# A change to a kernel

A Trainium2 kernel in Tile. Each change is traced through the code before it is run; then its result is given, and at the end why.

## The inputs

From the reference program:

~~~python
D_MODEL = 1024
BATCH = 1
SEQ = 512
DEPTH = 1
DEC_BATCH = 8
DEC_SEQ = 4
PAST_LEN = 4096
PAGE_SIZE = 128
D_MIX = D_MODEL
D_CONV = D_MIX // 2
CONV_W = 3
N_HEADS = 8
HEAD_DIM = (D_MIX - D_CONV) // N_HEADS
N_KV = 2
N_REP = N_HEADS // N_KV
ROT_DIM = HEAD_DIM // 4
ROPE_THETA = 500000.0
N_IDX_HEADS = 8
D_IDX = 64
IDX_ROT = D_IDX // 4
K_TOP = 256
Q_BLOCK = 128
D_FF = 128 * ((8 * D_MODEL // 3 + 127) // 128)
EPS = 1e-6
IN_WIDTHS = (D_CONV, D_CONV, D_CONV, N_HEADS * HEAD_DIM, N_KV * HEAD_DIM, N_KV * HEAD_DIM,
             N_IDX_HEADS * D_IDX, D_IDX, N_IDX_HEADS)
N_IN = sum(IN_WIDTHS)
kernel_name = "hymba_conv_dsa_macaron_step"
_first_inputs = setup_inputs
_narrow_inputs = setup_inputs
~~~

The reference program's inputs, by name, type and shape:

~~~text
x_prompt: float32 [1, 512, 1024]
x_sample: float32 [8, 4, 1024]
cache_k: float32 [1, 320, 128, 2, 64]
cache_v: float32 [1, 320, 128, 2, 64]
cache_idx_k: float32 [1, 320, 128, 64]
cache_conv: float32 [1, 8, 2, 512]
page_table: int32 [8, 32]
ffn1_norm: float32 [1, 1024]
ffn1_w_gate: float32 [1, 1024, 2816]
ffn1_w_up: float32 [1, 1024, 2816]
ffn1_w_down: float32 [1, 2816, 1024]
mix_norm: float32 [1, 1024]
w_in: float32 [1, 1024, 2888]
conv_w: float32 [1, 3, 512]
conv_b: float32 [1, 512]
q_norm: float32 [1, 64]
k_norm: float32 [1, 64]
w_out: float32 [1, 1024, 1024]
ffn2_norm: float32 [1, 1024]
ffn2_w_gate: float32 [1, 1024, 2816]
ffn2_w_up: float32 [1, 1024, 2816]
ffn2_w_down: float32 [1, 2816, 1024]
~~~

## The kernel

This version passes the check below. Parts that the changes do not touch are left out, as marked.

~~~python
from contextlib import ExitStack
import numpy as np
import concourse.bass as bass
from concourse import mybir
F32 = mybir.dt.float32
F32R = mybir.dt.float32r
BF16 = mybir.dt.bfloat16
F16 = mybir.dt.float16
I32 = mybir.dt.int32
AF = mybir.ActivationFunctionType
ALU = mybir.AluOpType
AX = mybir.AxisListType
PSUM = bass.MemoryType.PSUM
D, DFF, NS, NP = 1024, 2816, 32, 512
T = NS + NP
HT = T // 2
KC = D // 128
EPS = 1e-6
BLOCKS = [(0, 8), (8, 16), (16, 22)]
BIG = 1e30
FILL = -1.5e38
TAKEN = -3.0e38
K_P, K_S = 128, 256
NSEG, NEXT = 1024, 32
SCW = NSEG + NEXT
# ... lines 26 to 31 stand in the diff
    p = np.arange(128)
    c = {}
    half = 8
    inv = np.power(np.float32(500000.0), -np.arange(half, dtype=np.float32) * np.float32(2.0 / 16))
    pos = np.zeros((5, 128), np.float32)
    pos[0] = 4096 + p % 4
# ... lines 38 to 43 left out
    bp, jh, b2, rr, t = p // 32, (p // 16) % 2, (p // 8) % 2, (p // 4) % 2, p % 4
    e = np.arange(NEXT)
    eb, es = e // 4, e % 4
    valid = ((jh == 0) & (rr == 0))[:, None] & (eb[None, :] == (2 * bp + b2)[:, None]) & (es[None, :] <= t[:, None])
# ... lines 48 to 54 left out
    spos = (16 * jh + rr)[:, None] + 2 * (col // 128)[None, :] + 32 * (col % 128)[None, :]
    npos = np.concatenate([spos, np.broadcast_to(4096 + es, (128, NEXT))], axis=1)
    selb = np.zeros((128, 4, 128))
    for k in range(4):
        selb[:32, k, :] = (np.arange(32)[:, None] == ((2 * k + q2) * 4 + t2)[None, :])
    c["late"] = np.concatenate([65536 - npos, selb.reshape(128, 512)], axis=1).astype(np.float32)
# ... lines 61 to 63 left out
    b4, tt = p // 32, p % 4
    for s in range(2):
        b = 4 * s + b4
# ... lines 67 to 70 left out
    last = (jh == 1) & (rr == 1)
# ... lines 72 to 80 left out
class Trunk:
    def __init__(self, tc, ins, outs):
        self.tc, self.nc, self.i, self.o = tc, tc.nc, ins, outs
    def wunit(self, name):
        return self.ps.tile([128, 2, 512], F32, name=name, tag="w", bufs=2)
    def sunit(self, name):
        return self.ps.tile([128, 512], F32, name=name, tag="s", bufs=1)
    def funit(self, name):
        return self.ps.tile([128, 512], F32, name=name, tag="f", bufs=2)
    def tunit(self, name):
        return self.ps.tile([128, 512], F32, name=name, tag="t", bufs=1)
    def stream(self, srcs, n, m, split=True):
        nc = self.nc
        st = self.sp.tile([128, n * m], F32, name="wst", tag="wst", bufs=3)
        stv = st.rearrange("p (a b) -> p a b", a=n)
        for dst, src in srcs(stv):
            nc.sync.dma_start(dst, src)
        hi = self.sp.tile([128, n * m], F32R, name="whi", tag="whi", bufs=3)
        lo = self.sp.tile([128, n * m], F32R, name="wlo", tag="wlo", bufs=3)
        nc.scalar.activation(hi, st, AF.Copy)
        nc.vector.tensor_sub(lo, st, hi.bitcast(F32))
        return hi.rearrange("p (a b) -> p a b", a=n), lo.rearrange("p (a b) -> p a b", a=n)
# ... lines 103 to 107 left out
    def wmm(self, unit, parts, act, k0, k1, first=True, last=True):
        wh, wl = parts
        ah, al = act
        for k in range(k0, k1):
            for j, (a, b) in enumerate(((wh, ah), (wh, al), (wl, ah))):
# ... lines 113 to 115 left out
    def fmm(self, name, parts, act, n):
        wh, wl = parts
        ah, al = act
        res = []
        for hf in range(2):
            u = self.funit(name)
            for k in range(n):
                for j, (a, b) in enumerate(((wh, ah), (wh, al), (wl, ah))):
                    self.nc.tensor.matmul(u[:, :HT], a[:, k, :], b[:, k, hf * HT:(hf + 1) * HT],
                                          start=k == 0 and j == 0, stop=k == n - 1 and j == 2)
            yield hf, slice(hf * HT, (hf + 1) * HT), u[:, :HT]
    def split_act(self, c, gcol):
        nc = self.nc
        nc.scalar.activation(self.xh[:, c, :], self.x[:, c, :], AF.Copy, scale=gcol)
        nc.vector.scalar_tensor_tensor(self.xl[:, c, :], self.x[:, c, :], gcol, self.xh[:, c, :].bitcast(F32),
                                       op0=ALU.mult, op1=ALU.subtract)
    def new_act(self, pool=None):
        pool = pool or self.xp
        self.xh = pool.tile([128, KC, T], F32R, name="xh", tag="xh", bufs=1)
        self.xl = pool.tile([128, KC, T], F32R, name="xl", tag="xl", bufs=1)
    def sumsq(self, c):
        nc = self.nc
        if c == 0:
            self.S = self.sm.tile([128, T], F32, name="S", tag="S", bufs=1)
            nc.scalar.activation(self.S, self.x[:, c, :], AF.Square)
        else:
            self.sq = self.sm.tile([128, T], F32, name="sq", tag="sq", bufs=1)
# ... lines 143 to 145 left out
    def ntile(self, i):
        return (0, NS) if i == 0 else (NS + 128 * (i - 1), 128)
    def rms(self, ssq):
        nc = self.nc
        ms = self.sm.tile([128, 5], F32, name="ms", tag="ms", bufs=2)
        nc.vector.memset(ms, 1.0)
        nc.scalar.activation(ms[:NS, 0:1], ssq[:NS, 0:1], AF.Copy, scale=1.0 / D, bias=EPS)
        nc.scalar.activation(ms[:, 1:5], ssq[:, 1:5], AF.Copy, scale=1.0 / D, bias=EPS)
        self.rn = self.sm.tile([128, 5], F32, name="rn", tag="rn", bufs=2)
        nc.gpsimd.tensor_tensor(self.rn, ms, self.mhalf.to_broadcast([128, 5]), op=ALU.pow)
# ... lines 156 to 162 left out
    def spread(self):
        nc = self.nc
        u, v = self.sunit("rb"), self.tunit("rb0")
        for i in range(5):
            r, c0, n = (v, 0, NS) if i == 0 else (u, 128 * (i - 1), 128)
            nc.tensor.transpose(r[:, c0:c0 + n], self.rn[:n, i:i + 1].to_broadcast([n, 128]), self.ident[:n, :n])
        self.R = self.sm.tile([128, T], F32, name="R", tag="R", bufs=1)
        nc.vector.tensor_copy(self.R[:, NS:], u)
        nc.scalar.activation(self.R[:, :NS], v[:, :NS], AF.Copy)
    def ffn(self, wg, wu, wd, done, late=False):
        nc = self.nc
        wdv = wd.rearrange("(f p) n -> p f n", p=128)
        with self.tc.tile_pool(name="ffn", bufs=1) as fp:
            for f0, f1 in BLOCKS:
# ... lines 177 to 179 left out
                for f in range(f0, f1):
                    G = self.wunit("G")
                    self.wmm(G, self.cols(wg, f * 128, 128), (self.xh, self.xl), 0, KC)
                    if f == 0 and late:
                        self.rms_from_S()
                    U = self.wunit("U")
                    up = self.cols(wu, f * 128, 128)
                    if f == 0:
                        cut = 5 if late else 0
                        if cut:
                            self.wmm(U, up, (self.xh, self.xl), 0, cut, last=False)
                        self.spread()
                        R2 = self.R.rearrange("p (a b) -> p a b", a=2)
                        self.wmm(U, up, (self.xh, self.xl), cut, KC, first=not cut)
                    else:
                        self.wmm(U, up, (self.xh, self.xl), 0, KC)
# ... lines 196 to 205 left out
                for c in range(KC):
                    parts = self.stream(lambda stv: [(stv, wdv[:, f0:f1, c * 128:(c + 1) * 128])], nf, 128)
# ... lines 208 to 217 left out
    def begin(self):
# ... lines 219 to 223 left out
        self.ident = main[:, 0:128]; o = 128
# ... lines 225 to 231 left out
        pt = cp.tile([128, 8], I32, name="ptab")
# ... lines 233 to 241 left out
        with tc.tile_pool(name="init", bufs=1) as ip:
            pn = ip.tile([40, 128], F32, name="pn")
            xn = []
            for t in range(5):
                n = NS if t == 0 else 128
                xt = ip.tile([128, D], F32, name=f"xn{t}")
                src = i["x_sample"].rearrange("b t d -> (b t) d") if t == 0 else i["x_prompt"][0, 128 * (t - 1):128 * t, :]
# ... lines 249 to 259 left out
            for t in range(5):
                c0, n = self.ntile(t)
                w = self.wunit("xT").rearrange("p a (b t) -> p (a b) t", b=4)
                for c in range(KC):
                    nc.tensor.transpose(w[:, c, :n], xn[t][:n, c * 128:(c + 1) * 128], self.ident[:n, :n])
                if t < 4:
                    nc.vector.tensor_copy(self.x[:, :, c0:c0 + n], w[:, :, :n])
                    nc.scalar.activation(junk[:n], xn[t][:n], AF.Square, accum_out=ssq[:n, t:t + 1])
                else:
                    nc.vector.tensor_copy(self.x[:, :4, c0:c0 + n], w[:, :4, :n])
                    nc.scalar.activation(self.x[:, 4:, c0:c0 + n], w[:, 4:, :n], AF.Copy)
            for c in range(KC):
                self.split_act(c, self.par[:, c:c + 1])
            nc.scalar.activation(junk, xn[4], AF.Square, accum_out=ssq[:, 4:5])
# ... lines 274 to 281 left out
        nc.gpsimd.tensor_scalar(self.gunit, half[:, :128], WIDE, None, op0=ALU.mult)
        nc.gpsimd.tensor_scalar(self.gpos, half[:, :128], 2.0 * WIDE, None, op0=ALU.mult)
        nc.gpsimd.tensor_scalar(self.gneg, half[:, :128], -WIDE, None, op0=ALU.mult)
# ... lines 285 to 295 left out
        self.ik = cp.tile([128, 4, 8], I32, name="ik")
        base = cp.tile([128, 8], F32, name="pbase")
        nc.gpsimd.tensor_scalar(base, pt, 4.0, sub, op0=ALU.mult, op1=ALU.add)
        for q in range(2):
            nc.gpsimd.tensor_scalar(self.ii[:, q], base, 2.0, float(q), op0=ALU.mult, op1=ALU.add)
        for q in range(4):
            nc.gpsimd.tensor_scalar(self.ik[:, q], base, 4.0, float(q), op0=ALU.mult, op1=ALU.add)
    def nat(self, i, wparts, m):
        c0 = 0 if i == 0 else NS + 128 * (i - 1)
# ... lines 305 to 307 left out
        for hf, (wh, wl) in enumerate(wparts):
            for k in range(nk):
                kk = hf * nk + k
                for a, b in ((self.xh, wh), (self.xh, wl), (self.xl, wh)):
# ... lines 312 to 325 left out
    def qknorm(self, v, n, nh, gain):
        nc = self.nc
        sq = self.np_.tile([128, 4, 64], F32, name="qsq", tag="qsq", bufs=1)
        nc.gpsimd.tensor_tensor(sq[:n, :nh], v, v, op=ALU.mult)
        ms = self.np_.tile([128, 4], F32, name="qms", tag="qms", bufs=2)
        nc.vector.tensor_reduce(ms[:n, :nh], sq[:n, :nh], axis=AX.X, op=ALU.add)
        nc.vector.tensor_scalar(ms[:n, :nh], ms[:n, :nh], 1.0 / 64, EPS, op0=ALU.mult, op1=ALU.add)
        rs = self.np_.tile([128, 4], F32, name="qrs", tag="qrs", bufs=2)
        nc.gpsimd.tensor_tensor(rs[:n, :nh], ms[:n, :nh], self.mhalf[:n].to_broadcast([n, nh]), op=ALU.pow)
        nc.vector.tensor_mul(v, v, rs[:n, :nh][:, :, None].to_broadcast([n, nh, 64]))
        nc.gpsimd.tensor_tensor(v, v, gain[:n][:, None, :].to_broadcast([n, nh, 64]), op=ALU.mult)
# ... lines 337 to 340 left out
    def idx_group(self, g, i, parts):
        nc = self.nc
        n = NS if i == 0 else 128
        c0, _ = self.ntile(i)
        u = self.nat(i, parts, 256 if g < 2 else 72)
        r = self.rn[:n, i:i + 1]
        if g < 2:
            q = self.np_.tile([128, 4, 64], F32, name="nq", tag="nq", bufs=3)
            nc.scalar.activation(q[:n].rearrange("p a b -> p (a b)"), u[:n, :256], AF.Copy, scale=r)
            self.rope(q[:n], i, n, 4)
            if i == 0:
                dup = self.np_.tile([NS, 4, 2, 64], F32, name="dup", tag="dup", bufs=1)
# ... lines 353 to 355 left out
                for h in range(4):
                    nc.tensor.transpose(w[:, h * 32:(h + 1) * 32], dup[:, h].rearrange("p a b -> p (a b)"), self.ident[:NS, :NS])
                for rr in range(2):
                    nc.vector.tensor_copy(self.qbi[64 * rr:64 * rr + 64, :, rr, :, 4 * g:4 * g + 4],
                                          w[64 * rr:64 * rr + 64, :128].rearrange("p (h b t) -> p b t h", h=4, b=8))
            else:
                w = self.sunit("qiT")
                for a in range(2):
                    nc.tensor.transpose(w[:, a * 128:(a + 1) * 128], q[:, 2 * a:2 * a + 2].rearrange("p a b -> p (a b)"), self.ident)
                nc.scalar.activation(self.qiT[:, 2 * g:2 * g + 2, c0 - NS:c0 - NS + 128],
                                     w[:, :256].rearrange("p (a b) -> p a b", a=2), AF.Copy)
        else:
            k = self.np_.tile([128, 2, 64], F32, name="nk", tag="nk", bufs=2)
            nc.scalar.activation(k[:n, 0, :], u[:n, :64], AF.Copy, scale=r)
            nc.vector.tensor_scalar(self.wi[:n, i, :], u[:n, 64:72], r, None, op0=ALU.mult)
# ... lines 371 to 375 left out
            nc.tensor.transpose(w[:, :n], k[:n].rearrange("p a b -> p (a b)"), self.ident[:n, :n])
            if i == 0:
                nc.vector.tensor_copy(self.kix[:64, :], w[:64, :n])
            else:
                nc.vector.tensor_copy(self.kiT[:, c0 - NS:c0 - NS + 128], w[:, :n])
    def qkv_group(self, g, i, parts):
        nc = self.nc
        n = NS if i == 0 else 128
        c0, _ = self.ntile(i)
        u = self.nat(i, parts, 256)
        r = self.rn[:n, i:i + 1]
        q = self.np_.tile([128, 4, 64], F32, name="nq", tag="nq", bufs=3)
        if g < 2:
            nc.scalar.activation(q[:n].rearrange("p (c g) d -> p c g d", c=2),
                                 u[:n, :256].rearrange("p (g c d) -> p c g d", g=2, c=2), AF.Copy, scale=r)
            self.qknorm(q[:n], n, 4, self.gq)
            self.rope(q[:n], i, n, 4)
            w = self.sunit("qT")
            for a in range(2):
                nc.tensor.transpose(w[:, a * 128:a * 128 + n], q[:n, 2 * a:2 * a + 2].rearrange("p a b -> p (a b)"), self.ident[:n, :n])
            nc.scalar.activation(self.qT[:, 2 * g:2 * g + 2, c0:c0 + n],
                                 w[:, :256].rearrange("p (a b) -> p a b", a=2)[:, :, :n], AF.Copy)
        else:
            nc.scalar.activation(q[:n, 0:2].rearrange("p a b -> p (a b)"), u[:n, :128], AF.Copy, scale=r)
            nc.scalar.activation(self.vn[:n, i, :], u[:n, 128:256], AF.Copy, scale=r)
# ... lines 401 to 406 left out
            else:
                sl = slice(128 * (i - 1), 128 * i)
# ... lines 409 to 411 left out
            nc.tensor.transpose(w[:, :n], kf, self.ident[:n, :n])
            nc.vector.tensor_copy(self.kT[:, c0:c0 + n], w[:, :n])
    def gather(self, pool, cache, width, idx, name, tag, bufs):
        t = pool.tile([128, width], F32, name=name, tag=tag, bufs=bufs)
        flat = cache.rearrange("o n p h d -> (o n p h d)") if len(cache.shape) == 5 else cache.rearrange("o n p d -> (o n p d)")
        rows = flat.rearrange("(r w) -> r w", w=width)
        self.nc.gpsimd.indirect_dma_start(out=t, out_offset=None, in_=rows,
                                          in_offset=bass.IndirectOffsetOnAxis(ap=idx, axis=0))
        return t
    def key_transpose(self, kn, name):
        w = self.wunit("KTp")
# ... lines 423 to 434 stand in the diff
            nc.tensor.matmul(u[:, bp * 8:(bp + 1) * 8], selb[:NS, bp * 128:(bp + 1) * 128], self.wi[:NS, 0, :],
                             start=True, stop=True)
        wt = mp.tile([128, 4, 8], F32, name="wt")
        nc.vector.tensor_mul(wt, u[:, :32].rearrange("p (a b) -> p a b", a=4), self.oneh[:, None, :].to_broadcast([128, 4, 8]))
        wc = mp.tile([128, 4], F32, name="wc")
        nc.vector.tensor_reduce(wc, wt, axis=AX.X, op=ALU.add)
        wm = mp.tile([128, 4, 2, 32], F32, name="wm")
        nc.vector.memset(wm, 0.0)
        for bp in range(4):
            for jh in range(2):
                nc.vector.tensor_scalar(wm[:, bp, jh, 16 * jh:16 * jh + 16], self.pat, wc[:, bp:bp + 1], None, op0=ALU.mult)
# ... lines 446 to 448 left out
        for jh in range(2):
            SS = []
            for bp in range(4):
                kts = []
                for b2 in range(2):
                    b = 2 * bp + b2
                    kn = self.gather(self.kvp, self.i["cache_idx_k"], 1024, self.ii[:, jh, b:b + 1], "kn", "kv", KV)
                    kts.append(self.key_transpose(kn, "kt"))
                w = self.wunit("ssc")
                for hf in range(2):
                    for b2 in range(2):
                        nc.tensor.matmul(w[64 * b2:64 * b2 + 64, hf, :], self.qbi[:, 2 * bp + b2].rearrange("p r t h -> p (r t h)"),
                                         kts[b2][:, hf * 512:(hf + 1) * 512], start=True, stop=True)
                S = rp.tile([128, 1024], F32, name="Srel", tag="Srel", bufs=4)
                nc.scalar.activation(S, w.rearrange("p a b -> p (a b)"), AF.Relu)
                SS.append(S)
            for c in range(2):
                u = self.tunit("SC")
# ... lines 467 to 469 left out
                if jh == 0:
                    nc.scalar.activation(dst, u, AF.Copy, scale=IDX_SCALE)
                else:
                    nc.vector.scalar_tensor_tensor(dst, u, IDX_SCALE, dst, op0=ALU.mult, op1=ALU.add)
        sx = mp.tile([128, 4, NEXT], F32, name="sx")
        u = self.wunit("sxp")[:, 0, :]
# ... lines 476 to 479 left out
        nc.scalar.activation(sx, u[:, :4 * NEXT].rearrange("p (a b) -> p a b", a=4), AF.Relu)
        u = self.wunit("sxh")[:, 0, :]
# ... lines 482 to 484 left out
        nc.vector.scalar_tensor_tensor(ext, u[:, :NEXT], IDX_SCALE, self.valid, op0=ALU.mult, op1=ALU.mult)
        nc.vector.tensor_add(ext, ext, self.vfill)
    def sample_select(self, mp):
        nc = self.nc
        sc = self.sc
        junk = mp.tile([128, SCW], BF16, name="sjunk")
        junk2 = mp.tile([128, NACT], BF16, name="sjunk2")
        def vote(src, op, scalar, col, shared=True):
            cnt = mp.tile([128, 1], F16, name="cnt", tag="cnt", bufs=2)
            u = self.tunit("tot")
            d = slice(NACT if shared else 0, SCW)
            nc.tensor.matmul(u[:, 0:1], self.gpos if col is None else self.gunit, self.zero16 if col is None else col,
                             start=True, stop=False)
            with nc.allow_low_precision(reason="counts up to 1056 are exact in float16"):
                if shared:
                    ca = mp.tile([128, 1], F16, name="cnta", tag="cnta", bufs=2)
                    nc.scalar.activation(junk2, src[:, :NACT], AF.Sign, bias=scalar, scale=-1.0, accum_out=ca)
                nc.vector.tensor_scalar(junk[:, d], src[:, d], scalar, None, op0=op, op1=ALU.add, accum_out=cnt)
            if shared:
                nc.tensor.matmul(u[:, 0:1], self.gneg, ca, start=False, stop=False)
            nc.tensor.matmul(u[:, 0:1], self.gpos, cnt, start=False, stop=True)
            return u[:, 0:1]
        def pick(v, lo, hi, name):
# ... lines 508 to 513 stand in the diff
        step = mp.tile([128, 1], I32, name="step")
        nc.vector.tensor_scalar(step, al, 2.0, 1.0, op0=ALU.mult, op1=ALU.add)
        cand = mp.tile([128, 1], F32, name="cand0")
        nc.vector.tensor_scalar(cand.bitcast(I32), al, 1 << 30, None, op0=ALU.bitwise_xor)
        for bit in range(31):
            v = vote(sc, ALU.is_ge, cand, self.cshared)
            pair = mp.tile([128, 2], F32, name="pair", tag="pair", bufs=2)
            nc.vector.tensor_tensor(pair.bitcast(I32), self.flips[:, bit], cand.bitcast(I32).to_broadcast([128, 2]), op=ALU.bitwise_xor)
            cand = pick(v, pair[:, 0:1], pair[:, 1:2], "cand")
        up = mp.tile([128, 1], F32, name="up")
        nc.vector.tensor_tensor(up.bitcast(I32), cand.bitcast(I32), step, op=ALU.add)
        v = vote(sc, ALU.is_ge, up, self.calone, shared=False)
        thr = pick(v, cand, up, "thr")
# ... lines 527 to 534 stand in the diff
        for bit in range(12, -1, -1):
            v = vote(ev, ALU.is_gt, g, col)
            down = float(max(1, (1 << bit) >> 1))
            pair = mp.tile([128, 2], F32, name="pair", tag="pair", bufs=2)
            nc.vector.tensor_scalar(pair[:, 0:1], g, -down, None, op0=ALU.add)
            nc.vector.tensor_scalar(pair[:, 1:2], g, float(1 << bit) - down, None, op0=ALU.add)
            g = pick(v, pair[:, 0:1], pair[:, 1:2], "g")
        le = junk
        nc.vector.tensor_scalar(le, sc, thr, -BIG, op0=ALU.is_le, op1=ALU.mult)
        nc.vector.scalar_tensor_tensor(self.bias, ev, g, le, op0=ALU.is_le, op1=ALU.mult)
    def nat_a(self, A):
        for g in (2, 0, 1):
# ... lines 547 to 552 stand in the diff
            if g < 2:
                pieces = [(0, C_Q + 128 * g, 128), (128, C_Q + 256 + 128 * g, 128)]
            else:
                pieces = [(0, C_K, 256)]
# ... lines 557 to 562 stand in the diff
    def prompt_scores(self, pool):
        nc = self.nc
        for j in range(1, 4):
            N = 128 * (j + 1)
            W = self.pw[j]
            q0 = 128 * j
            for hp in range(4):
                w = self.wunit("isc")
# ... lines 571 to 594 stand in the diff
        w_in = self.i["w_in"][0]
        st = pool.tile([128, 4, 18], F32, name="cst")
        ccT = pool.tile([128, 4, 8, 2], F32, name="ccTs")
        act = (self.xh, self.xl)
        for c in range(4):
            ue = pool.tile([128, 2 + NP], F32, name="ue", tag="ue", bufs=1)
            us = pool.tile([128, 8, 6], F32, name="us", tag="us", bufs=1)
# ... lines 602 to 605 left out
            yield
            if c == 0:
# ... lines 608 to 610 left out
                for k in range(4):
                    nc.tensor.transpose(u[:, k * 16:(k + 1) * 16], cc[:, k * 128:(k + 1) * 128], self.ident[:16, :16])
# ... lines 613 to 615 left out
            for hf, hs, w in self.fmm("hc", self.cols(w_in, 1024 + c * 128, 128), act, KC):
                if hf == 0:
                    nc.vector.tensor_mul(us[:, :, 2:6], w[:, :NS].rearrange("p (b t) -> p b t", b=8),
                                         gc[:, :NS].rearrange("p (b t) -> p b t", b=8))
                    nc.vector.tensor_mul(ue[:, 2:2 + HT - NS], w[:, NS:], gc[:, NS:HT])
                else:
                    nc.vector.tensor_mul(ue[:, 2 + HT - NS:], w, gc[:, HT:])
            yield
            y = self.y[:, c, :]
            yp, ys = y[:, NS:], y[:, :NS].rearrange("p (b t) -> p b t", b=8)
# ... lines 626 to 628 left out
            nc.vector.tensor_scalar(yp, ue[:, 0:NP], wj(0), bcol, op0=ALU.mult, op1=ALU.add)
            nc.vector.tensor_scalar(ys, us[:, :, 0:4], wj(0), bcol, op0=ALU.mult, op1=ALU.add)
            for j in (1, 2):
                nc.vector.scalar_tensor_tensor(yp, ue[:, j:j + NP], wj(j), yp, op0=ALU.mult, op1=ALU.add)
                nc.vector.scalar_tensor_tensor(ys, us[:, :, j:j + 4], wj(j), ys, op0=ALU.mult, op1=ALU.add)
            nc.vector.tensor_mul(y, y, self.R)
            nc.gpsimd.tensor_copy(st[:, c, 0:2], ue[:, NP:NP + 2])
            nc.gpsimd.tensor_copy(st[:, c, 2:18].rearrange("p (b j) -> p b j", b=8), us[:, :, 4:6])
            for hf, hs, w in self.fmm("gb", self.cols(w_in, c * 128, 128), act, KC):
                nc.vector.tensor_mul(y[:, hs], w, y[:, hs])
            yield
        u = self.funit("cstT")
        for c in range(4):
            nc.tensor.transpose(u[:18, c * 128:(c + 1) * 128], st[:, c, :], self.ident)
        so = pool.tile([18, 512], F32, name="cso", tag="cc", bufs=1)
        nc.scalar.activation(so, u[:18, :], AF.Copy)
        nc.sync.dma_start(self.o["conv_prompt"].rearrange("o b j c -> (o b j) c"), so[0:2, :])
# ... lines 646 to 661 stand in the diff
            self.nc.tensor.matmul(w[:, rr, :], self.sel[:, st, q // 2, rr, :],
                                  self.bias[:, 512 * (q % 2):512 * (q % 2) + 512], start=alone, stop=True)
# ... lines 664 to 688 stand in the diff
                             self.kT[:, :NS], start=True, stop=False)
        nc.tensor.matmul(u[:, :NEXT], self.sel[:, st, 0, 0, :], self.bias[:, NSEG:], start=False, stop=True)
        nc.vector.tensor_scalar(Lx, u[:, :NEXT], 0.125, None, op0=ALU.mult, op1=ALU.max, accum_out=mx[:, 4:5])
        nm = ap.tile([128, 1], F32, name="nm", tag="nm", bufs=2)
        nc.vector.tensor_reduce(nm, mx, axis=AX.X, op=ALU.max, negate=True)
        sums = ap.tile([128, 5], F32, name="sums", tag="sums", bufs=2)
        for q in range(4):
            nc.scalar.activation(L[q], L[q], AF.Exp, bias=nm, accum_out=sums[:, q:q + 1])
        nc.scalar.activation(Lx, Lx, AF.Exp, bias=nm, accum_out=sums[:, 4:5])
# ... lines 698 to 704 stand in the diff
        nc.vector.tensor_copy(px, u[:NEXT, 0, :128])
# ... lines 706 to 771 stand in the diff
        act = act or (self.xh, self.xl)
        act = [a[:, 4 * part:4 * part + 4] for a in act]
        for c in range(KC):
            cs = slice(c * 128, (c + 1) * 128)
            def srcs(stv):
                if part == 0:
                    return [(stv, wv[0:512, cs].rearrange("(k p) n -> p k n", p=128))]
                return [(stv[64 * g:64 * g + 64], wv[512 + 256 * g:768 + 256 * g, cs].rearrange("(k p) n -> p k n", p=64))
                        for g in range(2)]
            parts = self.stream(srcs, 4, 128)
# ... lines 782 to 787 stand in the diff
        self.spread()
        A = [([(0, C_QI, 256)], 256), ([(0, C_QI + 256, 256)], 256), ([(0, C_KI, 72)], 72)]
        with tc.tile_pool(name="mid", bufs=1) as mp, tc.tile_pool(name="kvp", bufs=1) as self.kvp, ExitStack() as right:
            self.qT = mp.tile([128, 4, T], F32, name="qTs")
            self.kT = mp.tile([128, T], F32, name="kTs")
            self.vn = mp.tile([128, 5, 128], F32, name="vn")
            self.pw = {j: mp.tile([128, 128 * (j + 1)], F32, name=f"pw{j}") for j in range(1, 4)}
# ... lines 795 to 801 stand in the diff
                        tc.tile_pool(name="nat", bufs=1) as self.np_:
                    self.sc = sp.tile([128, SCW], F32, name="sc")
                    self.qiT = sb.tile([128, 4, NP], F32, name="qiTs")
                    self.kiT = sb.tile([128, NP], F32, name="kiTs")
                    self.wi = sb.tile([128, 5, 8], F32, name="wi")
                    self.wis = sb.tile([128, 5, 8], F32, name="wis")
                    self.qbi = sp.tile([128, 8, 2, 4, 8], F32, name="qbi")
                    self.kix = sp.tile([128, NS], F32, name="kix")
                    nc.gpsimd.memset(self.qbi, 0.0)
                    nc.gpsimd.memset(self.kix, 0.0)
                    for g in (2, 0, 1):
                        self.idx_group(g, 0, self.load_half(*A[g]))
                    with tc.tile_pool(name="srel", bufs=1, side="right") as rp:
# ... lines 815 to 845 stand in the diff
            self.new_act(self.xp2)
            def done(c):
                self.sumsq(c)
                self.split_act(c, self.par[:, 16 + c:17 + c])
            for c, _ in enumerate(self.w_out(1, act)):
                done(c)
    def run(self):
        tc, nc = self.tc, self.nc
        with ExitStack() as es:
            self.late_es = es
            self.cp = es.enter_context(tc.tile_pool(name="cp", bufs=1))
            self.xp = es.enter_context(tc.tile_pool(name="xp", bufs=1))
            self.sm = es.enter_context(tc.tile_pool(name="sm", bufs=1))
            self.sp = es.enter_context(tc.tile_pool(name="sp", bufs=1))
            self.ps = es.enter_context(tc.tile_pool(name="ps", bufs=1, space=PSUM))
# ... lines 861 to 869 left out
            with tc.tile_pool(name="yo", bufs=1) as yp:
                yn = yp.tile([128, 4, D], F32, name="yn")
                ys = yp.tile([NS, D], F32, name="ys")
                def done2(c):
                    w, v = self.funit("yT"), self.sunit("yS")
                    for t in range(1, 5):
                        c0, _ = self.ntile(t)
                        nc.tensor.transpose(w[:, 128 * (t - 1):128 * t], self.x[:, c, c0:c0 + 128], self.ident)
                    nc.tensor.transpose(v[:NS, :128], self.x[:, c, :NS], self.ident)
                    cs = slice(c * 128, (c + 1) * 128)
                    nc.scalar.activation(yn[:, :, cs], w.rearrange("p (a b) -> p a b", a=4), AF.Copy)
                    nc.vector.tensor_copy(ys[:, cs], v[:NS, :128])
                    if c in (3, 5, 6, 7):
                        h = slice({3: 0, 5: 4, 6: 6, 7: 7}[c] * 128, (c + 1) * 128)
# ... lines 884 to 886 left out
_INS = ["x_prompt", "x_sample", "cache_k", "cache_v", "cache_idx_k", "cache_conv", "page_table",
        "ffn1_norm", "ffn1_w_gate", "ffn1_w_up", "ffn1_w_down", "mix_norm", "w_in", "conv_w", "conv_b",
        "q_norm", "k_norm", "w_out", "ffn2_norm", "ffn2_w_gate", "ffn2_w_up", "ffn2_w_down"]
# ... lines 890 to 893 left out
def kernel(**inputs):
# ... lines 895 to 909 left out
    return tuple(r.results[0]["out_" + n] for n, _ in _OUTS)
~~~

## The check

Each version is built for the chip and then run in the instruction-level simulator with its race detector on. The run must end, and the outputs must be finite and agree with the reference within bounds. A version can fail by a data race, a semaphore race, a deadlock, NaN or inf, wrong values, a read of memory that it has not written, or a refusal by the build. The simulator fills memory that was never written with NaN and refuses most reads of bytes that still belong to an earlier tile. Tile gives a tile its slot at its first write; tiles of one tag take their slots in the order in which the code first writes them, while other ready work may be reordered; a deadlock over slots is found when the kernel is built.

## Change 1, to the kernel above

~~~diff
--- before.py
+++ after.py
@@ -26,6 +26,10 @@
 NACT = 512
 WIDE = 2.0 ** 112
 KV = 4
+PB = 6
+FIRST = "ABKI"
+SECOND = "D" + "sccsccspccspccspccspccC"
+THIRD = "SpwpwpwpwpwpwpwpwPW"
 C_Q, C_K, C_QI, C_KI = 1536, 2048, 2304, 2816
 IDX_SCALE = float(np.float32(64 ** -0.5 * 8 ** -0.5))
 def host_consts():
@@ -423,12 +427,13 @@
         wf = w.rearrange("p a b -> p (a b)")
         for r in range(8):
             self.nc.tensor.transpose(wf[:, r * 128:(r + 1) * 128], kn[:, r * 128:(r + 1) * 128], self.ident)
-        kt = self.ktp.tile([128, 1024], F32, name=name, tag="KT", bufs=4)
+        kt = self.ktp.tile([128, 1024], F32, name=name, tag="KT", bufs=3)
         self.nc.scalar.activation(kt, wf, AF.Copy)
         return kt
     def sample_scores(self, mp, rp):
         nc = self.nc
         selb = rp.tile([128, 512], F32, name="selb", tag="Srel", bufs=4)
+        nc.gpsimd.tensor_copy(selb[:, 0:1], self.rn[:, 0:1])
         nc.scalar.dma_start(selb, self.i["c_late"][:, SCW:])
         u = self.sunit("wsel")
         for bp in range(4):
@@ -508,6 +513,9 @@
             r = mp.tile([128, 1], F32, name=name, tag=name, bufs=2)
             nc.vector.tensor_scalar(r, v, lo, hi, op0=ALU.max, op1=ALU.min)
             return r
+        ev = mp.tile([128, SCW], F32, name="ev")
+        nc.gpsimd.tensor_copy(ev[:, 0:1], self.rn[:, 0:1])
+        nc.scalar.dma_start(ev, self.i["c_late"][:, :SCW])
         v = vote(sc, ALU.is_ge, 0.0, self.calone, shared=False)
         al = mp.tile([128, 1], I32, name="al0")
         nc.vector.tensor_scalar(al, v, 0.0, -1.0, op0=ALU.is_lt, op1=ALU.mult)
@@ -527,8 +535,6 @@
         v = vote(sc, ALU.is_gt, thr, None, shared=False)
         col = mp.tile([128, 1], F16, name="ncol")
         nc.vector.scalar_tensor_tensor(col, v, 0.25 / WIDE, self.cshared, op0=ALU.mult, op1=ALU.add)
-        ev = mp.tile([128, SCW], F32, name="ev")
-        nc.scalar.dma_start(ev, self.i["c_late"][:, :SCW])
         nc.vector.scalar_tensor_tensor(ev, sc, thr, ev, op0=ALU.is_equal, op1=ALU.mult)
         g = mp.tile([128, 1], F32, name="g0")
         nc.vector.memset(g, 65536.5 - 4096.0)
@@ -547,6 +553,7 @@
             parts = self.load_half(*A[g])
             for t in range(1, 5):
                 self.idx_group(g, t, parts)
+                yield
         self.nc.vector.tensor_scalar(self.wis[:, 1:5], self.wi[:, 1:5], IDX_SCALE, None, op0=ALU.mult)
     def nat_b(self):
         for g in range(3):
@@ -557,6 +564,7 @@
             parts = self.load_half(pieces, 256)
             for t in range(5):
                 self.qkv_group(g, t, parts)
+                yield
         for g in range(2):
             self.nc.vector.tensor_copy(self.qbd[64 * g:64 * g + 64, :, g].rearrange("p b c t -> p c b t"),
                                        self.qT[64 * g:64 * g + 64, :, :NS].rearrange("p c (b t) -> p c b t", b=8))
@@ -571,24 +579,27 @@
                 for s in range(2):
                     nc.tensor.matmul(w[:, s, :N], self.qiT[64 * s:64 * s + 64, hp, q0:q0 + 128], self.kiT[64 * s:64 * s + 64, :N],
                                      start=True, stop=True)
+                t = pool.tile([128, 2, 512], F32, name="rel", tag="rel", bufs=1)
+                nc.scalar.activation(t[:, :, :N], w[:, :, :N], AF.Relu)
                 for s in range(2):
                     h = 2 * hp + s
-                    t = pool.tile([128, 512], F32, name="rel", tag="rel", bufs=2)[:, :N]
-                    nc.scalar.activation(t, w[:, s, :N], AF.Relu)
                     wcol = self.wis[:, j + 1, h:h + 1]
                     if h == 0:
-                        nc.vector.tensor_scalar(W, t, wcol, None, op0=ALU.mult)
+                        nc.vector.tensor_scalar(W, t[:, s, :N], wcol, None, op0=ALU.mult)
                     else:
-                        nc.vector.scalar_tensor_tensor(W, t, wcol, W, op0=ALU.mult, op1=ALU.add)
+                        nc.vector.scalar_tensor_tensor(W, t[:, s, :N], wcol, W, op0=ALU.mult, op1=ALU.add)
             nc.vector.tensor_add(W[:, q0:], W[:, q0:], self.tri)
-    def prompt_select(self, j, pool):
-        nc = self.nc
-        W = self.pw[j]
-        for r in range(K_P // 8):
-            m8 = pool.tile([128, 8], F32, name="m8", tag="m8", bufs=2)
-            nc.vector.max(m8, W)
-            nc.vector.match_replace(W, m8, W, TAKEN)
-        nc.vector.tensor_scalar(W, W, -2.0e38, -BIG, op0=ALU.is_gt, op1=ALU.mult)
+            yield
+    def prompt_select(self, pool):
+        nc = self.nc
+        for j in range(1, 4):
+            W = self.pw[j]
+            for r in range(K_P // 8):
+                m8 = pool.tile([128, 8], F32, name="m8", tag="m8", bufs=2)
+                nc.vector.max(m8, W)
+                nc.vector.match_replace(W, m8, W, TAKEN)
+            nc.vector.tensor_scalar(W, W, -2.0e38, -BIG, op0=ALU.is_gt, op1=ALU.mult)
+            yield
     def conv(self, pool):
         nc = self.nc
         par = self.par
@@ -646,16 +657,15 @@
         nc.sync.dma_start(self.o["conv_sample"].rearrange("o b j c -> (o b j) c"), so[2:18, :])
     def qk(self, st, q, more):
         nc = self.nc
-        kts = []
+        w = None
         for b4 in range(4):
             b = 4 * st + b4
             kn = self.gather(self.kvp, self.i["cache_k"], 1024, self.ik[:, q, b:b + 1], "ckn", "kv", KV)
-            kts.append(self.key_transpose(kn, "KT").rearrange("p (a r b) -> p r a b", r=2, b=128))
-        w = self.wunit("lg")
-        for rr in range(2):
-            for b4 in range(4):
+            kt = self.key_transpose(kn, "KT").rearrange("p (a r b) -> p r a b", r=2, b=128)
+            w = w or self.wunit("lg")
+            for rr in range(2):
                 nc.tensor.matmul(w[32 * b4:32 * b4 + 32, rr, :], self.qbd[:, 4 * st + b4].rearrange("p g c t -> p (g c t)"),
-                                 kts[b4][:, rr], start=True, stop=not more)
+                                 kt[:, rr], start=True, stop=not more)
         return w
     def qk_bias(self, st, q, w, alone):
         for rr in range(2):
@@ -664,25 +674,14 @@
     def new_logits(self):
         return [self.rp.tile([128, 1024], F32, name=f"L{q}", tag=f"L{q}", bufs=1) for q in range(4)]
     def raw_logits(self, st):
-        L = self.new_logits()
+        self.L = {0: self.new_logits()}
         for q in range(4):
             w = self.qk(st, q, False)
-            self.nc.scalar.activation(L[q], w.rearrange("p a b -> p (a b)"), AF.Copy)
-        return L
-    def sample_attend(self, st, ap, L):
-        nc = self.nc
-        raw = L is not None
-        L = L or self.new_logits()
+            self.nc.scalar.activation(self.L[0][q], w.rearrange("p a b -> p (a b)"), AF.Copy)
+            yield
+    def logits_end(self, st, L, mx, ap):
+        nc = self.nc
         Lx = ap.tile([128, NEXT], F32, name="Lx", tag="Lx", bufs=2)
-        mx = ap.tile([128, 5], F32, name="mx", tag="mx", bufs=2)
-        for q in range(4):
-            w = self.wunit("lgb") if raw else self.qk(st, q, True)
-            self.qk_bias(st, q, w, raw)
-            wf = w.rearrange("p a b -> p (a b)")
-            if raw:
-                nc.vector.tensor_tensor_reduce(L[q], wf, L[q], 0.125, -3.0e38, op0=ALU.add, op1=ALU.max, accum_out=mx[:, q:q + 1])
-            else:
-                nc.vector.tensor_scalar(L[q], wf, 0.125, None, op0=ALU.mult, op1=ALU.max, accum_out=mx[:, q:q + 1])
         u = self.wunit("lgx")[:, 0, :]
         for b4 in range(4):
             nc.tensor.matmul(u[32 * b4:32 * b4 + 32, :NEXT], self.qbd[:, 4 * st + b4].rearrange("p g c t -> p (g c t)"),
@@ -698,7 +697,9 @@
         rs = ap.tile([128, 1], F32, name="rs", tag="rs", bufs=2)
         nc.vector.tensor_reduce(rs, sums, axis=AX.X, op=ALU.add)
         nc.vector.reciprocal(rs, rs)
-        O = self.tunit("O")
+        return Lx, rs
+    def pv_new(self, Lx, O, ap):
+        nc = self.nc
         u = self.wunit("PxT")
         nc.tensor.transpose(u[:NEXT, 0, :128], Lx, self.ident)
         px = ap.tile([NEXT, 128], F32, name="px", tag="px", bufs=1)
@@ -706,66 +707,111 @@
         for b4 in range(4):
             nc.tensor.matmul(O[32 * b4:32 * b4 + 32, :128], px[:, 32 * b4:32 * b4 + 32], self.vn[:NS, 0, :],
                              start=True, stop=False)
-        for q in range(4):
-            vs = [self.gather(self.kvp, self.i["cache_v"], 1024, self.ik[:, q, 4 * st + b4:4 * st + b4 + 1], "cvn", "kv", KV)
-                  for b4 in range(4)]
-            w = self.wunit("PT")
-            wf = w.rearrange("p a b -> p (a b)")
-            for c in range(8):
-                nc.tensor.transpose(wf[:, c * 128:(c + 1) * 128], L[q][:, c * 128:(c + 1) * 128], self.ident)
-            pt = ap.tile([128, 8, 128], F32, name="PTs", tag="PTs", bufs=2)
-            nc.scalar.activation(pt.rearrange("p a b -> p (a b)"), wf, AF.Copy)
+    def pv(self, st, q, L, O, ap):
+        nc = self.nc
+        vs = [self.gather(self.kvp, self.i["cache_v"], 1024, self.ik[:, q, 4 * st + b4:4 * st + b4 + 1], "cvn", "kv", KV)
+              for b4 in range(4)]
+        w = self.wunit("PT")
+        wf = w.rearrange("p a b -> p (a b)")
+        for c in range(8):
+            nc.tensor.transpose(wf[:, c * 128:(c + 1) * 128], L[q][:, c * 128:(c + 1) * 128], self.ident)
+        pt = ap.tile([128, 8, 128], F32, name="PTs", tag="PTs", bufs=1)
+        nc.scalar.activation(pt.rearrange("p a b -> p (a b)"), wf, AF.Copy)
+        for b4 in range(4):
             for c in range(8):
                 r = 2 * (c % 4) + c // 4
-                for b4 in range(4):
-                    nc.tensor.matmul(O[32 * b4:32 * b4 + 32, :128], pt[:, c, 32 * b4:32 * b4 + 32],
-                                     vs[b4][:, r * 128:(r + 1) * 128], start=False, stop=q == 3 and c == 7)
+                nc.tensor.matmul(O[32 * b4:32 * b4 + 32, :128], pt[:, c, 32 * b4:32 * b4 + 32],
+                                 vs[b4][:, r * 128:(r + 1) * 128], start=False, stop=q == 3 and c == 7)
+    def pv_end(self, st, O, rs, ap):
+        nc = self.nc
         On = ap.tile([128, 128], F32, name="On", tag="On", bufs=1)
         nc.scalar.activation(On, O[:, :128], AF.Copy, scale=rs)
         u = self.wunit("OT")[:, 0, :]
         nc.tensor.transpose(u[:, :128], On, self.ident)
-        OT = self.OT[st]
-        nc.vector.tensor_copy(OT, u[:, :128])
-    def sample_split(self, st):
-        nc = self.nc
         for g in range(2):
-            src = self.OT[st][64 * g:64 * g + 64, :].rearrange("p (b g c t) -> p g c b t", b=4, g=2, c=4)[:, g]
-            hi = self.xh[64 * g:64 * g + 64, 4:8, 16 * st:16 * st + 16].rearrange("p c (b t) -> p c b t", b=4)
-            lo = self.xl[64 * g:64 * g + 64, 4:8, 16 * st:16 * st + 16].rearrange("p c (b t) -> p c b t", b=4)
-            nc.scalar.activation(hi, src, AF.Copy)
-            nc.vector.tensor_sub(lo, src, hi.bitcast(F32))
-    def prompt_attend(self, j, g, ap):
+            gs = slice(64 * g, 64 * g + 64)
+            nc.vector.tensor_copy(self.qT[gs, :, 16 * st:16 * st + 16].rearrange("p c (b t) -> p c b t", b=4),
+                                  u[gs, :128].rearrange("p (b g c t) -> p g c b t", b=4, g=2, c=4)[:, g])
+    def sample_attend(self, ap):
+        nc = self.nc
+        L0 = self.L[0]
+        mx = [ap.tile([128, 5], F32, name="mx", tag="mx", bufs=2) for _ in range(2)]
+        for q in range(4):
+            w = self.wunit("lgb")
+            self.qk_bias(0, q, w, True)
+            nc.vector.tensor_tensor_reduce(L0[q], w.rearrange("p a b -> p (a b)"), L0[q], 0.125, -3.0e38,
+                                           op0=ALU.add, op1=ALU.max, accum_out=mx[0][:, q:q + 1])
+        Lx, rs = self.logits_end(0, L0, mx[0], ap)
+        O = self.tunit("O")
+        self.pv_new(Lx, O, ap)
+        yield
+        L1 = []
+        for q in range(4):
+            self.pv(0, q, L0, O, ap)
+            yield
+            w = self.qk(1, q, True)
+            self.qk_bias(1, q, w, False)
+            L1.append(self.rp.tile([128, 1024], F32, name=f"L{q}", tag=f"L{q}", bufs=1))
+            nc.vector.tensor_scalar(L1[q], w.rearrange("p a b -> p (a b)"), 0.125, None, op0=ALU.mult, op1=ALU.max,
+                                    accum_out=mx[1][:, q:q + 1])
+            yield
+        self.pv_end(0, O, rs, ap)
+        Lx, rs = self.logits_end(1, L1, mx[1], ap)
+        O = self.tunit("O")
+        self.pv_new(Lx, O, ap)
+        yield
+        for q in range(4):
+            self.pv(1, q, L1, O, ap)
+            yield
+        self.pv_end(1, O, rs, ap)
+        yield
+    def prompt_softmax(self, j, g, ap):
         nc = self.nc
         N = 128 * (j + 1)
         q0 = NS + 128 * j
         gs = slice(64 * g, 64 * g + 64)
-        P = ap.tile([128, 4, 512], F32, name="P", tag="P", bufs=2)
+        P = [ap.tile([128, 512], F32, name="P", tag="P", bufs=PB) for _ in range(4)]
         mx = ap.tile([128, 4], F32, name="pmx", tag="pmx", bufs=2)
         for c in range(4):
             w = self.funit("plg")
             nc.tensor.matmul(w[:, :N], self.qT[gs, c, q0:q0 + 128], self.kT[gs, NS:NS + N], start=True, stop=True)
-            nc.vector.tensor_tensor_reduce(P[:, c, :N], w[:, :N], self.pw[j], 0.125, -3.0e38, op0=ALU.add, op1=ALU.max,
+            nc.vector.tensor_tensor_reduce(P[c][:, :N], w[:, :N], self.pw[j], 0.125, -3.0e38, op0=ALU.add, op1=ALU.max,
                                            accum_out=mx[:, c:c + 1])
         nm = ap.tile([128, 4], F32, name="pnm", tag="pnm", bufs=2)
         nc.vector.tensor_scalar(nm, mx, -1.0, None, op0=ALU.mult)
         sm = ap.tile([128, 4], F32, name="psm", tag="psm", bufs=2)
         for c in range(4):
-            nc.scalar.activation(P[:, c, :N], P[:, c, :N], AF.Exp, bias=nm[:, c:c + 1], accum_out=sm[:, c:c + 1])
+            nc.scalar.activation(P[c][:, :N], P[c][:, :N], AF.Exp, bias=nm[:, c:c + 1], accum_out=sm[:, c:c + 1])
         nc.vector.reciprocal(sm, sm)
         for c in range(4):
-            nc.vector.tensor_scalar(P[:, c, :N], P[:, c, :N], sm[:, c:c + 1], None, op0=ALU.mult)
+            nc.vector.tensor_scalar(P[c][:, :N], P[c][:, :N], sm[:, c:c + 1], None, op0=ALU.mult)
+        return P
+    def prompt_values(self, j, g, P, ap):
+        nc = self.nc
+        q0 = NS + 128 * j
+        gs = slice(64 * g, 64 * g + 64)
         O = self.sunit("pO")
         for kt in range(j + 1):
             w = self.funit("pPT")
             for c in range(4):
-                nc.tensor.transpose(w[:, c * 128:(c + 1) * 128], P[:, c, kt * 128:(kt + 1) * 128], self.ident)
+                nc.tensor.transpose(w[:, c * 128:(c + 1) * 128], P[c][:, kt * 128:(kt + 1) * 128], self.ident)
             pt = ap.tile([128, 512], F32, name="pPTs", tag="pPTs", bufs=2)
             nc.scalar.activation(pt, w, AF.Copy)
             nc.tensor.matmul(O[gs, :], self.vn[:, kt + 1, gs], pt, start=kt == 0, stop=kt == j)
-        Ov = O[gs].rearrange("p (c t) -> p c t", c=4)
-        hi = self.xh[gs, 4:8, q0:q0 + 128]
-        nc.scalar.activation(hi, Ov, AF.Copy)
-        nc.vector.tensor_sub(self.xl[gs, 4:8, q0:q0 + 128], Ov, hi.bitcast(F32))
+        nc.scalar.activation(self.qT[gs, :, q0:q0 + 128], O[gs].rearrange("p (c t) -> p c t", c=4), AF.Copy)
+    def prompt_attend(self, ap):
+        units = [(j, g) for j in range(4) for g in range(2)]
+        P = self.prompt_softmax(*units[0], ap)
+        yield
+        for n, u in enumerate(units):
+            nxt = self.prompt_softmax(*units[n + 1], ap) if n + 1 < len(units) else None
+            yield
+            self.prompt_values(*u, P, ap)
+            P = nxt
+            yield
+    def split(self, src, c):
+        self.nc.scalar.activation(self.xh[:, c, :], src, AF.Copy)
+        self.nc.vector.tensor_sub(self.xl[:, c, :], src, self.xh[:, c, :].bitcast(F32))
     def w_out(self, part, act=None):
         nc = self.nc
         wv = self.i["w_out"][0]
@@ -782,6 +828,14 @@
             for hf, hs, Y in self.fmm("Yo", parts, act, 4):
                 nc.vector.tensor_add(self.x[:, c, hs], Y, self.x[:, c, hs])
             yield
+    def steps(self, order, **parts):
+        for c in order:
+            if c.isupper():
+                for _ in parts.pop(c.lower()):
+                    pass
+            elif next(parts[c], self) is self:
+                raise ValueError(f"no step {c} is left")
+        return parts
     def mixer(self):
         nc, tc, i = self.nc, self.tc, self.i
         self.rms_from_S()
@@ -795,7 +849,6 @@
             self.pw[0] = self.tri
             self.bias = mp.tile([128, SCW], BF16, name="bias")
             self.qbd = mp.tile([128, 8, 2, 4, 4], F32, name="qbd")
-            self.OT = [mp.tile([128, 128], F32, name=f"OTs{st}") for st in range(2)]
             nc.gpsimd.memset(self.qbd, 0.0)
             with tc.tile_pool(name="ktp", bufs=1) as self.ktp:
                 with tc.tile_pool(name="sel", bufs=1) as sp, tc.tile_pool(name="selb", bufs=1) as sb, \
@@ -815,31 +868,20 @@
                         self.sample_scores(sp, rp)
                     self.sample_select(sp)
                     self.rp = right.enter_context(tc.tile_pool(name="lgt", bufs=1, side="right"))
-                    self.nat_a(A)
-                    self.nat_b()
-                    L = self.raw_logits(0)
-                    self.prompt_scores(self.rp)
-                with tc.tile_pool(name="att", bufs=1) as ap:
-                    self.sample_attend(0, ap, L)
-                    self.sample_attend(1, ap, None)
-                    for j in range(1, 4):
-                        self.prompt_select(j, mp)
+                    rel = sb
+                    self.steps(FIRST, a=self.nat_a(A), b=self.nat_b(), k=self.raw_logits(0), i=self.prompt_scores(rel),
+                               d=self.prompt_select(mp))
+                with tc.tile_pool(name="att", bufs=1) as ap, tc.tile_pool(name="patt", bufs=1) as pp:
                     with tc.tile_pool(name="cvp", bufs=1) as cvp:
                         self.y = cvp.tile([128, 4, T], F32, name="yc")
-                        for _ in self.conv(cvp):
-                            pass
+                        rest = self.steps(SECOND, s=self.sample_attend(ap), d=self.prompt_select(mp), p=self.prompt_attend(pp),
+                                          c=self.conv(cvp))
                         self.new_act()
                         for c in range(4):
-                            nc.scalar.activation(self.xh[:, c, :], self.y[:, c, :], AF.Copy)
-                            nc.vector.tensor_sub(self.xl[:, c, :], self.y[:, c, :], self.xh[:, c, :].bitcast(F32))
-                    for st in range(2):
-                        self.sample_split(st)
-                    with tc.tile_pool(name="patt", bufs=1) as pp:
-                        w0 = self.w_out(0)
-                        for j in range(4):
-                            for g in range(2):
-                                self.prompt_attend(j, g, pp)
-                                next(w0)
+                            self.split(self.y[:, c, :], c)
+                    self.steps(THIRD, w=self.w_out(0), **rest)
+                    for c in range(4):
+                        self.split(self.qT[:, c, :], 4 + c)
             right.close()
             act = (self.xh, self.xl)
             self.xp2 = self.late_es.enter_context(tc.tile_pool(name="xp2", bufs=1, side="right"))
~~~

### Trace

1. Inventory, in diff order.
   - Constants: `PB = 6` and the order strings FIRST, SECOND and THIRD.
   - `key_transpose`: tag KT goes from 4 to 3 slots of 4 KiB.
   - `sample_scores` and `sample_select`: a one-column gpsimd write goes before the DMAs into `selb` and `ev`, and `ev` moves earlier.
   - `nat_a`, `nat_b`, `prompt_scores`, `prompt_select` and `raw_logits` become generators.
   - `prompt_scores`: `rel` becomes one [128,2,512] tile, in pool `sb`.
   - `qk`: matmuls follow each key transpose, so `lg` is taken after the first KTp.
   - `sample_attend` is split into parts. L1 reuses tags L0..L3, PTs drops to 1 slot, and results go to `qT[:, :, 0:32]`.
   - `prompt_attend` is split into softmax and values, pipelined by one unit. P becomes four [128,512] tiles per unit, tag P, bufs=PB. Results go to `qT`.
   - `mixer`: OT is dropped, `patt` is open beside `att` and `cvp`, and splits of `qT` fill xh/xl 4..7.

2. Do the order strings exhaust a generator early and raise ValueError? SECOND after D is s cc, s cc, then four times s p cc, then C: 6 s, 4 p, 12 c. The printed `conv` has three yields per chunk over four chunks, 12 in all, and C runs the tail. `sample_attend` yields 1+8+1+4+1 = 15 times, so six `next` calls are fine. `prompt_attend` yields 1+16 = 17 times; 4 plus THIRD's 8 is 12, then P drains it. `w_out(0)` yields KC = 8 times against 8 w, then W. No exhaustion on the printed lines.

3. `selb` and `ev`: is `self.rn[:, 0:1]` written on all 128 rows? `nc.vector.memset(ms, 1.0)` covers rows 32..127 of column 0, and the pow writes all of `rn`. The DMA then replaces the whole of `selb` and `ev`; Tile orders that write after write. No unwritten byte is read.

4. `rel`: the ACT read `w[:, :, :N]` spans two PSUM banks and writes SBUF, then DVE reads `t[:, s, :N]`. That covers exactly the columns written. `wis` is written when `nat_a` finishes, and A precedes I in "ABKI".

5. `qk` with tag w (2 slots): KTp(0) takes one and is copied out, `lg` takes another, KTp(1) takes the freed one, and KTp(2) reuses that after `activation(kt, wf, ...)`. For KT, each `kt` is read by its two matmuls before the fourth tile needs a slot. This moves along, with `lg` held throughout. Each b4 writes partitions 32*b4, a quadrant of its own, so the start flags clear only their own bits. In the path with `more`, the bias matmul adds afterwards with start=False.

6. L tags: does L1[q] wait for something later? Its first write is the DVE `tensor_scalar` after `self.pv(0, q, L0, O, ap)`, whose eight transposes are the last reads of L0[q]. The slot frees from earlier code. Tag t holds O from `pv_new` to `pv_end`, and the second O is first written after `self.pv_end(0, O, rs, ap)`. In `pv`, four gathers fill the four kv slots; their matmuls need only `pt` and O, and the b4-outer order frees the gathers one by one.

7. Do the `qT` overwrites destroy live queries? Sample columns 0..31 were copied to `qbd` in `nat_b`, and later logits use `qbd`. `prompt_values(j,g)` writes rows gs, columns of block j. The softmax of (j,1) reads the other 64 rows, and the next block reads other columns. In `w_out` part 1, row 64g+p of chunk k takes head (g, k), which matches the qT layout. Values are preserved.

8. Prompt pipeline: how many P tiles are alive? Unit 0 (j=0, g=0): `P = [ap.tile(... tag="P", bufs=PB) for _ in range(4)]`, first written by `tensor_tensor_reduce(P[c][:, :N], ...)`. That takes P slots 0..3. Then `nxt = self.prompt_softmax(*units[n + 1], ap)` is issued in full before `self.prompt_values(*u, P, ap)`. Unit 1 takes slots 4 and 5 for c=0 and 1. Its c=2 tile needs a slot of unit 0. Unit 0's tiles are read last by `nc.tensor.transpose(w[...], P[c][:, kt * 128:...], self.ident)` in `prompt_values`, which is later code. Eight tiles are wanted against six slots.

9. Can the later values work run ahead and free one? Its transposes need unit 0's finished P, which is ready, and a PSUM tile from `w = self.funit("pPT")`, tag f, bufs=2. Tiles of tag f are first written in code order: plg(1,0), plg(1,1), plg(1,2), plg(1,3), then pPT(0,kt=0).
   - plg(1,0) and plg(1,1) are drained by their reduces into P slots 4 and 5, which frees both f slots.
   - plg(1,2) and plg(1,3) are then written by matmuls that need only qT, kT and an f slot. They hold both f slots.
   - The c=2 reduce reads plg(1,2) but cannot write P: no slot. The c=3 reduce needs yet another P tile, later in the same tag order.
   - pPT(0,0) cannot be written until plg(1,2) or plg(1,3) is released.
   
   The cycle is closed: c=2 reduce → release of unit 0's P[0] → unit 0's transposes → an f slot → release of plg(1,2) → c=2 reduce. Reordering of ready work cannot break it, because all four first writes of plg precede pPT within tag f.

10. Is the pipeline bypassed somewhere? The first p in SECOND issues softmax(0). The second issues softmax(1) and reaches the yield; the third issues values(0). Conv chunks between them also use `fmm` tiles of tag f, but those queue behind plg(1,3) and free no P slot. Even alone, two adjacent units give the cycle. A smaller N changes nothing, since each P tile takes a whole slot.

11. Space: `patt` adds 6*2048 + 2*2048 = 16384 bytes plus small tiles beside `cvp`. Against it stand PTs -4096, KT -4096, `rel` out of `rp` -4096 and OT -1024, so growth is about 3 KiB. The constant pool and parts of conv are left out, so the total cannot be formed. In the sel phase `rel` adds 4 KiB to `sb` and KT gives 4 KiB back.

12. Weighing: values, reads and step counts close on the printed lines. The six-slot P tag with a look-ahead of a whole four-tile unit, combined with the two-slot tag f shared by `plg` and `pPT`, gives a wait cycle on every schedule. A refusal for space is possible but not shown. The forecast is that the build will find a deadlock over slots, at the third P tile of the second prompt unit.

Verdict before the run: it deadlocks (chance of passing: 4 in 100).

### Result

The version deadlocked.

~~~text
DeadlockException: Deadlock detected!
Tile xh_8316 (needed by I-8318, InstActivation from kernel.py::813) is waiting for a slot of tag 'xh' (without tag= or offset=, a tile's tag is its name) of pool 'xp' (bufs=1); all of that tag's slots are held by xh_3791.
Tile ue_8029 (needed by I-8179, InstMemset from kernel.py::625) is waiting for a slot of tag 'ue' (without tag= or offset=, a tile's tag is its name) of pool 'cvp' (bufs=1); all of that tag's slots are held by ue_7756.
Tile us_8030 (needed by I-8180, InstTensorCopy from kernel.py::626) is waiting for a slot of tag 'us' (without tag= or offset=, a tile's tag is its name) of pool 'cvp' (bufs=1); all of that tag's slots are held by us_7757.
Tile whi_8034 (needed by I-8036, InstActivation from kernel.py::104) is waiting for a slot of tag 'whi' (without tag= or offset=, a tile's tag is its name) of pool 'sp' (bufs=3); all of that tag's slots are held by whi_7761, whi_7822, whi_7973.
Tile P_7729 (needed by I-7740, InstCustomDveAnt from kernel.py::778) is waiting for a slot of tag 'P' (without tag= or offset=, a tile's tag is its name) of pool 'patt' (bufs=6); all of that tag's slots are held by P_7511, P_7512, P_7513, P_7514, P_7727, P_7728.
Tile gc_7765 (needed by I-7766, InstMatmult from kernel.py::128) is waiting for a slot of tag 'f' of pool 'ps' (bufs=2); all of that tag's slots are held by plg_7738, plg_7741.
Tile wst_8818 (needed by I-8819, InstDMACopy from kernel.py::101) is waiting for a slot of tag 'wst' (without tag= or offset=, a tile's tag is its name) of pool 'sp' (bufs=3); all of that tag's slots are held by wst_8032, wst_8181, wst_8249.
If the tiles on a line above must be live at the same time, raise bufs= for their tag or give some of them another tag.
  line 949, in kernel: with tile.TileContext(nc) as tc:
~~~

## Trying a fix

Step 9 found it: P_7729 is unit 1's c=2 tile, P_7727 and P_7728 took the last two of six slots, and plg_7738 and plg_7741 hold tag f. Issuing only two next-unit tiles before the values fits six slots without the space of PB = 8.

~~~diff
--- before.py
+++ after.py
@@ -774,4 +774,6 @@
         mx = ap.tile([128, 4], F32, name="pmx", tag="pmx", bufs=2)
         for c in range(4):
+            if c == 2:
+                yield P
             w = self.funit("plg")
             nc.tensor.matmul(w[:, :N], self.qT[gs, c, q0:q0 + 128], self.kT[gs, NS:NS + N], start=True, stop=True)
@@ -786,5 +788,5 @@
         for c in range(4):
             nc.vector.tensor_scalar(P[c][:, :N], P[c][:, :N], sm[:, c:c + 1], None, op0=ALU.mult)
-        return P
+        yield P
     def prompt_values(self, j, g, P, ap):
         nc = self.nc
@@ -802,11 +804,14 @@
     def prompt_attend(self, ap):
         units = [(j, g) for j in range(4) for g in range(2)]
-        P = self.prompt_softmax(*units[0], ap)
+        s = self.prompt_softmax(*units[0], ap)
+        next(s)
+        P = next(s)
         yield
         for n, u in enumerate(units):
-            nxt = self.prompt_softmax(*units[n + 1], ap) if n + 1 < len(units) else None
+            s = self.prompt_softmax(*units[n + 1], ap) if n + 1 < len(units) else iter((None, None))
+            next(s)
             yield
             self.prompt_values(*u, P, ap)
-            P = nxt
+            P = next(s)
             yield
     def split(self, src, c):
~~~

Four finished tiles plus two ahead fill exactly six slots. Both early plg tiles drain, so conv, w_out and pPT can take tag f, and the last two P tiles follow the transposes that free their slots. The outer generator still yields 17 times, and no pool grows. The space total beside cvp and a later fault that the deadlock hid remain open, but the slot cycle itself is gone. Chance of passing: 80 in 100.

The patched version passed the check.

The run confirms that the count closes: four finished tiles and two ahead fit six slots, and the pools fit; the patched version was not run on a chip. The patch cures the fault for the check. It gives up part of the look-ahead: the c=2 and c=3 logits, the exponentials and the scaling of the next unit now follow the current values in the code. `PB = 8` is another place, with its space unproven.

## Why change 1 failed

The stated check supplies the rule: tiles of one tag are first written in code order, so a later tile of a tag cannot pass one that waits. Slots that only later code frees must be counted together with those that the code before it takes, over every tag that both share. Before the change, each unit ran its values right after its softmax, and tag `P` held two whole units, so no look-ahead asked for more.

On a chip. The build stops while the instructions are being ordered, so no program exists and nothing reaches a chip.

The trace in hindsight. The forecast of a deadlock was right, at the place it named. Steps 8 and 9 decided it: "Eight tiles are wanted against six slots", and c=2 and c=3 holding both `f` slots.

Step 9 is false in one place: "then pPT(0,kt=0)". The tile after plg(1,3) in tag `f` is the conv's gc_7765, since `values(0)` is issued only at the third p; step 10 notes the conv tiles. The cycle stands.

Recounts hold: 15, 17 and 12 yields, 16384 bytes, about 3 KiB growth (3072). Step 2 leans partly on left-out conv lines; the patched version keeps the order strings and passed, so no string asks for more steps than its generator has. Step 11 left the space total open. The patched version has the same pools and slot sizes and passed, so the space suffices.

To carry over. When a change issues the next unit's producer before the current unit's consumer, count the slots for both units together, and check whether producer and consumer also share a small second tag, as `plg` and `pPT` do here.
